# A change to a kernel

A Trainium2 kernel in raw Bass. Each change is traced through the code before it is run; then its result is given, and at the end why.

## The inputs

From the reference program:

~~~python
D_MODEL = 2048
BATCH = 1
SEQ = 256
DEPTH = 1
CHUNK = 64
D_MIX = D_MODEL
D_A = D_MIX // 2
D_B = D_MIX - D_A
GROUP_DIM = 64
N_GROUPS_A = D_A // GROUP_DIM
N_GROUPS_B = D_B // GROUP_DIM
CONV_A_WIDTH = 3
CONV_B_WIDTH = 31
D_IN = 3 * D_A + 2 * D_B
D_FF = 4 * D_MODEL
EPS = 1e-6
DEPTH_2 = 2
N_A_LAYERS = DEPTH_2 // 2
N_B_LAYERS = DEPTH_2 - N_A_LAYERS
RMS_EPS = 1e-6
E_A = D_MODEL
POOL_WINDOWS = (2, 4, 8, 16)
N_POOL_GROUPS = len(POOL_WINDOWS)
POOL_GROUP_DIM = E_A // N_POOL_GROUPS
HEAD_DIM = 128
HEADS_PER_GROUP = D_MODEL // HEAD_DIM
DILATED_PAIRS = ((128, 1), (512, 4), (2048, 16))
N_DIL_GROUPS = len(DILATED_PAIRS)
E_B = HEADS_PER_GROUP * HEAD_DIM
ROPE_THETA = 10000.0
NEG_INF = -1e30
_drawn_inputs = setup_inputs
def setup_inputs(seed=0):
    out = dict(first_inputs(seed))
    for name, value in second_inputs(seed + 1).items():
        if name != "x":
            out[name + "_2"] = value
    return out
def setup_inputs(seed=0):
    import zlib
    import numpy as np
    out = dict(_drawn_inputs(seed))
    spreads = {}
    factors = {'conv_b_bias': 2.733,
     'ln_b_gain': 5.51,
     'ln_b_bias': 6.906,
     'mix_post_gain': 3.548,
     'mlp_pre_gain': 4.074,
     'mlp_post_gain': 4.588,
     'norm_kv_2': 4.753,
     'norm_b_2': 4.571}
    for name, (base, spread) in spreads.items():
        noise = np.random.default_rng([zlib.crc32(name.encode()), seed]).standard_normal(out[name].shape)
        drawn = base * np.exp(spread * noise) if base else spread * noise
        out[name] = __import__('jax').numpy.asarray(drawn.astype(out[name].dtype))
    for name, factor in factors.items():
        out[name] = (out[name] * factor).astype(out[name].dtype)
    return out
~~~

## The kernel

This version passes the check below. Parts that the changes do not touch are left out, as marked.

~~~python
from contextlib import ExitStack
import numpy as np
import concourse.bass as bass
from concourse import mybir
from concourse.alu_op_type import AluOpType as ALU
F32 = mybir.dt.float32
F32R = mybir.dt.float32r
ACT = mybir.ActivationFunctionType
AX_X = mybir.AxisListType.X
P = 128
TOKENS = 256
HALVES = TOKENS // P
D = 2048
KT = D // P
D_A = D // 2
TILES_A = D_A // P
D_FF = 4 * D
# ... lines 18 to 20 left out
ROOT = D ** -0.5
HEADS = D // P
# ... lines 23 to 29 left out
BANK = 512
UNIT = 1024
RAW_SLOTS = 4
SPLIT_SLOTS = 8
NARROW = 256
WIDE = 512
SUPER = 1024
SUPERS = D_FF // SUPER
# ... lines 38 to 44 stand in the diff
CONV_OPS = 3 * TAPS_OUT
CONV_UNITS = 16
TAP_SLOTS = 4
ROW_CONV_B = 0
ROW_CONV_A = ROW_CONV_B + CONV_B
ROW_BIAS_B = ROW_CONV_A + CONV_A
ROW_LN_GAIN = ROW_BIAS_B + 1
ROW_LN_BIAS = ROW_LN_GAIN + 1
ROW_SCALE = ROW_LN_BIAS + 1
ROWS = ROW_SCALE + 2
class Signal:
    def __init__(self, sem):
        self.sem = sem
        self.count = 0
        self.values = {}
        self.counted = False
    def inc(self, *events, by=1):
        self.count += by
        for event in events:
            self.values[event] = self.count
        return self.sem, by
    def at(self, event):
        return self.sem, self.values[event] if self.counted else 1
# ... lines 68 to 72 left out
class Aside:
    def __init__(self):
        self.left = []
    def add(self, steps):
        self.left.append(steps)
    def begin(self, steps):
        next(steps)
        self.left.append(steps)
    def step(self):
        while self.left:
            try:
                next(self.left[0])
                return
            except StopIteration:
                self.left.pop(0)
    def finish(self):
        while self.left:
            self.step()
def run_all(steps):
    for _ in steps:
        pass
# ... lines 94 to 104 left out
        self.count = len(self.units)
        self.direct = False
        self.id = self.at = self.last = self.pair = self.bank = self.before = self.freed = None
def build(nc, t, out):
    ctx = ExitStack()
    with ctx:
        def sb(name, shape, dt=F32):
            return ctx.enter_context(nc.sbuf_tensor(name, shape, dt))
        signals = []
        def signal(name):
            signals.append(Signal(ctx.enter_context(nc.semaphore(name))))
            return signals[-1]
# ... lines 117 to 121 left out
        resid = sb("resid", [P, HALVES, D])
        wide_rows = sb("wide_rows", [P, HALVES, D])
        ident = sb("ident", [P, P])
# ... lines 125 to 133 left out
        sumsq = sb("sumsq", [P, HALVES, 8])
        rstd = sb("rstd", [P, HALVES])
# ... lines 136 to 138 left out
        value = sb("value", [P, 2, BANK])
        banks = ctx.enter_context(nc.psum_tensor("job_banks", [P, 4, BANK], F32))
        aux = ctx.enter_context(nc.psum_tensor("aux_banks", [P, 4, BANK], F32))
        raw_ready = [signal(f"raw_ready{i}") for i in range(RAW_SLOTS)]
# ... lines 143 to 145 left out
        x_ready = [signal(f"x_ready{i}") for i in range(HALVES)]
# ... lines 147 to 151 left out
        rows_turned = signal("rows_turned")
# ... lines 153 to 155 left out
        weights_turned = signal("weights_turned")
        attended = signal("attended")
        high_done = signal("high_done")
        x_high = signal("x_high")
        part_copied = signal("part_copied")
        squared = signal("squared")
        kept = signal("kept")
# ... lines 163 to 168 stand in the diff
        centred_squared = signal("centred_squared")
        deviation = signal("deviation")
        exped = signal("exped")
        weighed = signal("weighed")
        pt_copied = signal("pt_copied")
        low_done = signal("low_done")
        x_low = signal("x_low")
# ... lines 176 to 178 left out
        mean_square = signal("mean_square")
        row_scaled = signal("row_scaled")
# ... lines 181 to 192 left out
        rstd_made = signal("rstd_made")
# ... lines 194 to 202 left out
        mix_b = [j for i in range(pairs) for j in (parts_in[4][i], parts_in[3][i])]
        mix_a = [j for i in range(pairs) for j in (parts_in[1][i], parts_in[2][i], parts_in[0][i])]
        begun = [Job(w_out, 0, TILES_A, c * WIDE, True) for c in range(EARLY)]
# ... lines 206 to 233 left out
        for job in mix_b[2:] + mix_a + group_jobs:
# ... lines 235 to 237 left out
        turns = 0
        for n, job in enumerate(order):
# ... lines 240 to 257 left out
        for job in ended + proj:
            job.freed = [(squared, (job.id, half)) for half in (0, 1)]
        for job in down[0] + vals:
# ... lines 261 to 268 left out
        for i, job in enumerate(group_jobs):
# ... lines 270 to 283 left out
        squares = wide_rows[:, 1, :].rearrange("p (j n) -> p j n", j=TILES_A)
# ... lines 285 to 290 left out
        silu_gate = wide_rows[:, :, :].rearrange("p h (j n) -> p (h j) n", n=TOKENS)
        key_t = resid[:, :, :].rearrange("p h (j n) -> p (h j) n", n=TOKENS)
# ... lines 293 to 297 left out
        cos = rope[:, 0, :].unsqueeze(1).to_broadcast([P, 2, TOKENS])
        sin = rope[:, 1, :].unsqueeze(1).to_broadcast([P, 2, TOKENS])
        resid_dram = t["residual"].rearrange("(h p) n -> p h n", p=P)
        out_v = out.rearrange("b (h p) n -> p (b h) n", p=P)
        def scores_of(half):
            flat = aux[:, half:half + 2, :].rearrange("p a n -> p (a n)")[:, 0:(half + 1) * GROUPS * P]
            return flat.rearrange("p (g n) -> p g n", g=GROUPS)
# ... lines 305 to 310 stand in the diff
            return banks[:, bank, :] if bank < 4 else aux[:, bank - 2, :]
        def pair_of(job):
            return banks[:, 2 * job.pair:2 * job.pair + 2, :]
        def of_job(job):
            if job.direct:
                return bank_at(job.bank).rearrange("p (f n) -> p f n", f=2)
            return value_of(job)
# ... lines 318 to 321 left out
        def value_of(job):
            return value[:, job.pair, :].rearrange("p (f n) -> p f n", f=2)
        def parts_of_x(buf, kts, halves):
            toks = slice(halves[0] * P, (halves[-1] + 1) * P)
            return bufs[buf][:, kts, 0, toks], bufs[buf][:, kts, 1, toks]
        BOTH = (0, 1)
        def four(c):
            return slice(4 * c, 4 * c + 4)
# ... lines 330 to 342 left out
        def sync(e):
            issued = 0
            def loads(upto):
                nonlocal issued
                while issued <= min(upto, total - 1):
                    n, slot = issued, issued % RAW_SLOTS
                    src, k = units[n]
                    dst = raw[:, slot, :].rearrange("p (k n) -> p k n", k=k)
                    if n >= RAW_SLOTS:
                        e.wait_ge(*low_done.at(n - RAW_SLOTS))
                    e.dma_start(dst, src).then_inc(*raw_ready[slot].inc(n, by=16))
                    issued += 1
            def through(job):
                loads(job.last + SPLIT_SLOTS + RAW_SLOTS - 1)
            def load_row(i, name, src):
# ... lines 358 to 367 stand in the diff
                     (staging[ROW_LN_GAIN:ROW_LN_GAIN + 1, :], t["ln_b_gain"]),
                     (staging[ROW_LN_BIAS:ROW_LN_BIAS + 1, :], t["ln_b_bias"]),
                     (staging[ROW_SCALE:ROW_SCALE + 2, :], t["scale_a_2"][0].rearrange("(a n) -> a n", a=2))]
            for dst, src in small:
                e.dma_start(dst, src).then_inc(*vectors_ready.inc("vectors", by=16))
            loads(SPLIT_SLOTS + RAW_SLOTS - 2)
            through(begun[-1])
            e.wait_ge(*x_low.at(("y_a", pairs - 1)))
            e.wait_ge(*x_low.at(("y_b", pairs - 1)))
            load_row(0, "mix_post", t["mix_post_gain"][0])
            load_row(1, "mlp_pre", t["mlp_pre_gain"][0])
# ... lines 379 to 381 left out
            load_row(0, "mlp_post", t["mlp_post_gain"][0])
            e.wait_ge(*row_scaled.at(("up", 1, 3)))
            load_row(1, "norm_a", t["norm_a_2"][0])
            through(up[1][-1])
            for dst, src in ((rope[:, :, :], t["c_rope"]), (masks[:, :, :], t["c_masks"]),
                             (counts[:, :, :], t["c_counts"])):
                e.dma_start(dst, src).then_inc(*const_ready.inc("consts", by=16))
            through(grp[-1][-1])
            e.wait_ge(*x_low.at(("pooled", N_POOL - 1)))
# ... lines 391 to 393 left out
            for i in range(HALVES):
                e.wait_ge(*squared.at(("x_a", len(proj_a) - 1, i)))
                e.dma_start(resid_dram[:, i, :], resid[:, i, :]).then_inc(*spilled[i].inc("x", by=16))
# ... lines 397 to 401 left out
            e.dma_start(resid[:, :, :], resid_dram).then_inc(*reloaded.inc("x", by=16))
            through(proj_b[-1])
            for half in range(HALVES):
                for c in (2, 0, 3, 1):
                    cols = PIECES[c]
                    e.wait_ge(*(finished if c < 2 else row_scaled).at(("final", half, c)))
                    e.dma_start(out_v[:, half, cols], wide_rows[:, half, cols]).then_inc(*stored.inc("out", by=16))
            e.wait_ge(*stored.at("out"))
        def tensor(e):
            aside = Aside()
            seen = set()
            def x_there(event):
                if event is not None and event not in seen:
                    seen.add(event)
                    e.wait_ge(*x_low.at(event))
# ... lines 417 to 421 left out
            def direct_unit(job, buf, first, u, comes):
# ... lines 423 to 430 left out
                for k in range(job.per_unit):
# ... lines 432 to 435 left out
                    for f in range(2):
                        cols = slice(f * P, (f + 1) * P)
                        e.matmul(o[:, f, :], wh[:, k, cols], xh, start=kt == 0 and f == 0, stop=False)
                        e.matmul(o[:, f, :], wh[:, k, cols], xl, start=False, stop=False)
                        made = e.matmul(o[:, f, :], wl[:, k, cols], xh, start=False,
                                        stop=kt == job.tiles - 1 and f == 1)
                made.then_inc(*unit_used.inc(n))
            def narrow_unit(job, buf, first, u, halves, low_halves, comes):
                n = job.at + u
                s = n % SPLIT_SLOTS
                wh = high[:, s, :].rearrange("p (k n) -> p k n", n=NARROW)
                wl = low[:, s, :].rearrange("p (k n) -> p k n", n=NARROW)
                x = bufs[buf]
                toks = slice(halves[0] * P, (halves[-1] + 1) * P)
                low_toks = slice(low_halves[0] * P, (low_halves[-1] + 1) * P) if low_halves else None
                e.wait_ge(*(low_done.at(n) if low_halves else high_done.at(n)))
                for k in range(job.per_unit):
                    kt = u * job.per_unit + k
                    for h in sorted(set(halves) | set(low_halves)):
                        x_there(comes(first + kt, h))
                    opens = kt == 0 and halves[0] == 0
                    for f in range(2):
                        bank = 2 * job.pair + f
                        if opens:
                            bank_free(job, f)
                        o = banks[:, bank, :].rearrange("p (a n) -> p a n", a=2)
                        if len(halves) == 2:
                            o_both, rhs = banks[:, bank, :], x[:, first + kt, :, :].rearrange("p a n -> p (a n)")
                        else:
                            o_both, rhs = o[:, :, toks], x[:, first + kt, :, toks]
                        made = e.matmul(o_both, wh[:, k, f * P:(f + 1) * P], rhs, start=opens, stop=False)
                    for f in range(2 if low_halves else 0):
                        o = banks[:, 2 * job.pair + f, :].rearrange("p (a n) -> p a n", a=2)
                        made = e.matmul(o[:, 0, low_toks], wl[:, k, f * P:(f + 1) * P], x[:, first + kt, 0, low_toks],
                                        start=False, stop=kt == job.tiles - 1)
                if halves[-1] == 1:
                    made.then_inc(*unit_used.inc(n))
            def narrow(job, buf, comes, first=0):
                for u in range(job.count):
                    if job.direct:
                        direct_unit(job, buf, first, u, comes)
# ... lines 477 to 507 stand in the diff
                soon, last = BEGUN[name]
                first_pass(two, "a", by_four(name), soon)
                next(turns)
                first_pass(two, "a", by_four(name), last)
                run_all(turns)
                second_pass(two, "a", by_four(name), soon + last)
            def wide_unit(job, buf, first, u, half, opens, closes, comes):
                n = job.at + u
                s = n % SPLIT_SLOTS
                wh = high[:, s, :].rearrange("p (k n) -> p k n", n=WIDE)
                wl = low[:, s, :].rearrange("p (k n) -> p k n", n=WIDE)
                o, x = bank_at(2 * job.pair + half), bufs[buf]
                toks = slice(half * P, (half + 1) * P)
# ... lines 521 to 524 left out
                for k in range(job.per_unit):
                    kt = u * job.per_unit + k
                    x_there(comes(first + kt, half))
# ... lines 528 to 530 left out
                    made = e.matmul(o, xl, wh[:, k, :], start=False, stop=closes and kt == job.tiles - 1)
                return made
            def wide(job, buf, comes, first=0, opens=True, closes=True):
                for u in range(job.count):
                    made = wide_unit(job, buf, first, u, 0, opens, closes, comes)
                    if u == job.count - 1:
                        made.then_inc(*unit_used.inc(("half", job.id)))
                    made = wide_unit(job, buf, first, u, 1, opens, closes, comes)
                    made.then_inc(*unit_used.inc(job.at + u))
                    aside.step()
            def wide_by_half(jobs, buf, comes, first, after_first):
                for half in range(HALVES):
                    for job in jobs:
                        for u in range(job.count):
                            made = wide_unit(job, buf, first, u, half, True, True, comes)
                            if half == 1:
                                made.then_inc(*unit_used.inc(job.at + u))
                                aside.step()
                            elif u == job.count - 1:
                                made.then_inc(*unit_used.inc(("half", job.id)))
                    if half == 0:
                        aside.begin(after_first())
            def turned(name, half, pause, each=1, before=None):
                for _ in range(pause):
                    yield
                n = wide_rows[:, half, :]
                for c in range(len(PIECES)):
                    e.wait_ge(*row_scaled.at((name, half, c)))
                    if before is not None:
                        x_there((*before, c))
                    for i in range(WIDE // P):
                        k = c * (WIDE // P) + i
                        made = e.transpose(aux[:, c, i * P:(i + 1) * P], n[:, k * P:(k + 1) * P], ident[:, :])
                    made.then_inc(*rows_turned.inc((name, half, c)))
                    if pause and (c + 1) % each == 0:
                        yield
# ... lines 567 to 572 stand in the diff
                x_there(("mix", 1, 3))
                for j in range(TILES_A):
                    made = e.transpose(aux[:, 3, j * ROWS:(j + 1) * ROWS], staging[:, j * P:(j + 1) * P],
                                       ident[0:ROWS, 0:ROWS])
                made.then_inc(*features_turned.inc("features"))
            def mean_of(name, src, bank):
                e.wait_ge(*layer_normed.at(("summed", name)))
                e.matmul(aux[:, bank, 0:TOKENS], mean_ones[:, :], src, start=True, stop=True).then_inc(
                    *averaged.inc(name))
            def layer_norm():
                for _ in range(4):
                    yield
                e.wait_ge(*consts_made.at("ones"))
                mean_of("mean", squares[:, TILES_A - 1, :], 0)
                for _ in range(4):
                    yield
                mean_of("square", squares[:, 0, :], 1)
                yield
# ... lines 591 to 598 stand in the diff
                narrow(mix_b[2 * i + 1], "a", by_four("mix"))
                aside.add(convolve_pauses())
            aside.add(layer_norm())
            for job in mix_a:
                narrow(job, "a", by_four("mix"))
            def mixed_comes(k, h):
                return ("y_a", k // 2) if k < TILES_A else ("y_b", (k - TILES_A) // 2)
            for job in begun:
                if job.pair == 2:
                    x_there(("mix", 1, 2))
                    e.wait_ge(*features_made.at("features"))
                wide(job, "b", mixed_comes, 0, True, False)
            aside.finish()
            for job in ended:
                wide(job, "b", mixed_comes, TILES_A, False, True)
            def add_normed(name, half, pause):
                yield from turned(name, half, pause, 2)
# ... lines 616 to 663 left out
            def attend(head):
# ... lines 665 to 669 left out
                for half in range(HALVES):
# ... lines 671 to 677 left out
                    for g in range(GROUPS):
                        made = e.matmul(scores_of(half)[:, g, :], q[:, g, half * P:(half + 1) * P],
                                        key_t[:, head, 0:(half + 1) * P], start=True, stop=True)
                    made.then_inc(*scored.inc((head, half)))
# ... lines 682 to 686 left out
                for blk in range(3):
                    own = weights_of(min(blk, 1))[:, 0, max(blk - 1, 0) * P:max(blk, 1) * P]
                    made = e.transpose(aux[:, 3, blk * P:(blk + 1) * P], own, ident[:, :])
                made.then_inc(*weights_turned.inc(head))
                for _ in range(1 if head < HEADS - 4 else 2):
                    yield
                cols = slice(head * P, (head + 1) * P)
# ... lines 694 to 697 left out
                made = e.matmul(aux[:, 3, P:2 * P], wide_rows[:, 1, cols], pt_buf[:, 2 * P:3 * P],
                                start=False, stop=True)
                made.then_inc(*attended.inc(head))
# ... lines 701 to 723 left out
        def scalar(e):
# ... lines 725 to 727 left out
            def highs(upto):
                nonlocal highs_made
                while highs_made <= min(upto, total - 1):
                    n, r, s = highs_made, highs_made % RAW_SLOTS, highs_made % SPLIT_SLOTS
                    e.wait_ge(*raw_ready[r].at(n))
                    if n >= SPLIT_SLOTS:
                        e.wait_ge(*unit_used.at(n - SPLIT_SLOTS))
                    e.activation(high[:, s, :], raw[:, r, :], ACT.Copy).then_inc(*high_done.inc(n))
                    highs_made += 1
# ... lines 737 to 746 left out
            def part(job):
                e.wait_ge(*unit_used.at(job.last))
                part_there(job.pair)
                e.activation(part_of(job), pair_of(job)[:, :, TOKENS:2 * TOKENS], ACT.Copy).then_inc(
                    *part_copied.inc(job.id))
                part_free[job.pair] = (gathered, (job.id, 0))
            def squares_of(event, half, c, src, junk):
                e.activation(junk, src, ACT.Square, scale=ROOT, accum_out=sumsq[:, half, c:c + 1]).then_inc(*squared.inc(*event))
            def split(event, buf, kts, halves, src, scale=1.0):
                e.activation(parts_of_x(buf, kts, halves)[0], src, ACT.Copy, scale=scale).then_inc(*x_high.inc(event))
            def turned(name, half, buf, pause, each=1, free=None):
                for _ in range(pause):
                    yield
                for c in range(len(PIECES)):
                    e.wait_ge(*rows_turned.at((name, half, c)))
                    if free is not None and c == 0:
                        e.wait_ge(*unit_used.at(free))
                    split((name, half, c), buf, four(c), (half,), aux[:, c, :].rearrange("p (k n) -> p k n", n=P))
                    if pause and (c + 1) % each == 0:
                        yield
# ... lines 767 to 772 stand in the diff
            def squares_of_x(half, pieces):
# ... lines 774 to 787 stand in the diff
                e.wait_ge(*layer_normed.at(("centred", 1)))
                e.activation(squares, conv, ACT.Square).then_inc(*centred_squared.inc("all"))
                yield
                yield
                yield
                yield
                e.wait_ge(*averaged.at("square"))
                e.activation(inv, aux[:, 1, 0:TOKENS], ACT.Sqrt, bias=eps[:, 0:1]).then_inc(*deviation.inc("sqrt"))
                yield
                def split_normed(i):
                    two = slice(2 * i, 2 * i + 2)
                    e.wait_ge(*product.at(("y_b", i)))
                    split(("y_b", i), "b", slice(TILES_A + 2 * i, TILES_A + 2 * i + 2), BOTH, squares[:, two, :], 0.5)
                for i in range(pairs):
                    two = slice(2 * i, 2 * i + 2)
                    e.wait_ge(*layer_normed.at(("scaled", i)))
                    for j in (2 * i, 2 * i + 1):
                        e.activation(conv[:, j, :], conv[:, j, :], ACT.Identity, scale=column(ROW_LN_GAIN, j),
                                     bias=column(ROW_LN_BIAS, j)).then_inc(*normed.inc(j))
                    e.wait_ge(*normed.at(2 * i + 1))
                    e.activation(squares[:, two, :], conv[:, two, :], ACT.Tanh, scale=0.5).then_inc(
# ... lines 809 to 814 left out
            def convolve(i):
                tiles = (2 * i, 2 * i + 1)
                e.wait_ge(*g_made.at(i))
                if i == 0:
                    e.wait_ge(*features_made.at("features"))
# ... lines 820 to 822 left out
                for k in range(1, TAPS_OUT + 1):
# ... lines 824 to 829 left out
                    for f, j in enumerate(tiles):
                        made = e.activation(products_of(k)[:, f, :], gpad[:, j, tap:tap + TOKENS], ACT.Copy,
                                            scale=column(ROW_CONV_B + tap, j))
                    made.then_inc(*tapped.inc((i, k)))
# ... lines 834 to 837 left out
            for i in range(pairs):
# ... lines 839 to 847 left out
                e.activation(gate_tanh, of_job(gate), ACT.Tanh, scale=0.5).then_inc(*squashed.inc(("gate_b", i)))
# ... lines 849 to 853 left out
            for i in range(pairs):
# ... lines 855 to 857 left out
                if i:
                    e.wait_ge(*x_low.at(("y_a", i - 1)))
                e.activation(cvpad[:, :, CONV_A - 1:], of_job(c_job), ACT.Copy).then_inc(*kept.inc(("c", i)))
                units_of(v_job)
                for n in range(b_job.at, b_job.last + 1):
                    freed(n)
                    if n == b_job.at:
                        e.wait_ge(*product.at(("cv", i)))
                        for f in range(2):
                            e.activation(conv3[:, f, :], cvpad[:, f, 0:TOKENS], ACT.Copy,
                                         scale=column(ROW_CONV_A, 2 * i + f)).then_inc(*conv_begun.inc(("a", i, f)))
# ... lines 869 to 887 left out
            after = proj[0].at + SPLIT_SLOTS
# ... lines 889 to 910 left out
            def take_down(s, c, half):
                job, dst = down[s][c], wide_rows[:, half, PIECES[c]]
                if s == 0:
                    e.wait_ge(*unit_used.at(("half", job.id) if half == 0 else job.last))
                    e.activation(dst, banks[:, 2 * job.pair + half, :], ACT.Copy).then_inc(*kept.inc((job.id, half)))
# ... lines 916 to 939 left out
            after = down[s][2].at + SPLIT_SLOTS
# ... lines 941 to 958 left out
            for i, job in enumerate(pool_u):
# ... lines 960 to 964 left out
                if j == 0:
                    e.wait_ge(*(x_low.at(("pooled", g - 1)) if g else pads_made.at("pool")))
                e.activation(u_buf[:, 2 * j:2 * j + 2, POOL_PAD:], value_of(job), ACT.Copy).then_inc(
# ... lines 968 to 976 left out
            for kind, i, job in gates_and_groups:
# ... lines 978 to 988 left out
                e.activation(dst, value_of(job), ACT.Tanh, scale=0.5).then_inc(*squashed.inc(("pool_gate", i)))
                e.wait_ge(*product.at(("pool_gate", i)))
                for j in (2 * i, 2 * i + 1):
                    e.activation(silu_gate[:, j, :], silu_gate[:, j, :], ACT.Copy,
                                 scale=column(ROW_SCALE + j // TILES_A, j % TILES_A)).then_inc(*gate_scaled.inc(j))
# ... lines 994 to 1010 left out
            def keep_vals(c):
                job = vals[c]
                for half in range(HALVES):
                    e.wait_ge(*unit_used.at(("half", job.id) if half == 0 else job.last))
                    if c == 0:
                        e.wait_ge(*rows_turned.at(("queries", half, 3)))
                    e.activation(wide_rows[:, half, PIECES[c]], banks[:, 2 * job.pair + half, :],
                                 ACT.Copy).then_inc(*kept.inc((job.id, half)))
# ... lines 1019 to 1035 left out
            def attend(head):
# ... lines 1037 to 1045 left out
                for half in range(HALVES):
                    st, w = soft[:, half, :], weights_of(half)[:, 0, :]
                    e.wait_ge(*softened.at(("summed", head, half)))
                    e.activation(w, w, ACT.Copy, scale=st[:, 3:4]).then_inc(*weighed.inc((head, half)))
# ... lines 1050 to 1054 left out
                else:
                    e.wait_ge(*x_low.at(("grp", N_POOL - 1)))
                e.activation(pt_buf, aux[:, 3, 0:3 * P], ACT.Copy).then_inc(*pt_copied.inc(head))
# ... lines 1058 to 1075 left out
            def gated(i):
                job = gates[i]
                e.wait_ge(*gathered.at((job.id, 0)))
                e.activation(part_of(job), value_of(job), ACT.Tanh, scale=0.5).then_inc(*squashed.inc(("gate", i)))
# ... lines 1080 to 1093 left out
            def final_norm(half):
                e.wait_ge(*rstd_made.at(("final", half)))
                for c in range(2):
                    n = wide_rows[:, half, PIECES[c]]
                    e.wait_ge(*product.at(("final", half, c)))
                    e.activation(n, n, ACT.Copy, scale=rstd[:, half:half + 1]).then_inc(
# ... lines 1100 to 1109 left out
        def vector(e):
# ... lines 1111 to 1113 left out
            def lows(upto):
                nonlocal lows_made
                while lows_made <= min(upto, total - 1):
                    n, r, s = lows_made, lows_made % RAW_SLOTS, lows_made % SPLIT_SLOTS
                    e.wait_ge(*high_done.at(n))
                    e.tensor_tensor(low[:, s, :], raw[:, r, :], high[:, s, :].bitcast(F32),
                                    ALU.subtract).then_inc(*low_done.inc(n))
                    lows_made += 1
# ... lines 1122 to 1127 left out
            def gather(job):
# ... lines 1129 to 1132 left out
                e.tensor_tensor(value_of(job), pair_of(job)[:, :, 0:TOKENS], part_of(job), ALU.add).then_inc(
                    *gathered.inc((job.id, 0), (job.id, 1)))
            def split(event, buf, kts, halves, src, scale=1.0):
                hi, lo = parts_of_x(buf, kts, halves)
                e.wait_ge(*x_high.at(event))
                if scale == 1.0:
                    e.tensor_tensor(lo, src, hi.bitcast(F32), ALU.subtract).then_inc(*x_low.inc(event))
                else:
                    e.scalar_tensor_tensor(lo, src, scale, hi.bitcast(F32), ALU.mult, ALU.subtract).then_inc(
                        *x_low.inc(event))
            def mean_squares(name, half, summed):
                e.wait_ge(*squared.at(summed))
                e.wait_ge(*consts_made.at("summand"))
                e.tensor_reduce(sumsq[:, half, 7:8], sumsq[:, half, 0:len(PIECES) + 1], AX_X, ALU.add).then_inc(
                    *mean_square.inc((name, half)))
            def scale_rows(name, half, row, gain):
                h, n = resid[:, half, :], wide_rows[:, half, :]
                e.wait_ge(*rstd_made.at((name, half)))
                e.wait_ge(*row_ready[row].at(gain))
                for c, cols in enumerate(PIECES):
                    e.scalar_tensor_tensor(n[:, cols], h[:, cols], rstd[:, half:half + 1], rows[row][:, cols],
                                           ALU.mult, ALU.mult).then_inc(*row_scaled.inc((name, half, c)))
            def turned(name, half, buf, pause, each=1):
                for _ in range(pause):
                    yield
                for c in range(len(PIECES)):
                    split((name, half, c), buf, four(c), (half,), aux[:, c, :].rearrange("p (k n) -> p k n", n=P))
                    if pause and (c + 1) % each == 0:
                        yield
            e.memset(eps[:, :], EPS).then_inc(*consts_made.inc("eps"))
# ... lines 1163 to 1182 stand in the diff
                    for f in range(2):
                        j = 2 * i + f
                        if pauses_before(k, f):
                            yield
                        if k == 1:
                            e.wait_ge(*conv_begun.at(j))
                        else:
                            e.wait_ge(*conv_b_done.at(("sum", i, k - 1)))
                        e.scalar_tensor_tensor(conv[:, j, :], gpad[:, j, k:k + TOKENS], column(ROW_CONV_B + k, j),
                                               conv[:, j, :], ALU.mult, ALU.add).then_inc(*conv_b_done.inc((j, k)))
# ... lines 1193 to 1196 left out
                    e.tensor_tensor(conv[:, two, :], conv[:, two, :], products_of(k), ALU.add).then_inc(
                        *conv_b_done.inc(("sum", i, k)))
                yield
            def add_tiles(name, step, dst, a, b):
                e.tensor_tensor(squares[:, dst, :], a, b, ALU.add).then_inc(*layer_normed.inc((step, name)))
                e.wait_ge(*layer_normed.at((step, name)))
            def layer_norm():
# ... lines 1204 to 1213 left out
                for i in range(2):
                    part = conv[:, i * TILES_A // 2:(i + 1) * TILES_A // 2, :]
                    e.tensor_tensor(part, part, mean, ALU.subtract).then_inc(*layer_normed.inc(("centred", i)))
# ... lines 1217 to 1228 left out
                def scale_normed(i):
                    two = slice(2 * i, 2 * i + 2)
                    e.tensor_tensor(conv[:, two, :], conv[:, two, :], inv_twice, ALU.mult).then_inc(
                        *layer_normed.inc(("scaled", i)))
                def gate_normed(i):
                    two = slice(2 * i, 2 * i + 2)
                    e.wait_ge(*squashed.at(("y_b", i)))
                    e.scalar_tensor_tensor(squares[:, two, :], squares[:, two, :], 1.0, conv[:, two, :],
                                           ALU.add, ALU.mult).then_inc(*product.inc(("y_b", i)))
                def split_normed(i):
                    two = slice(2 * i, 2 * i + 2)
# ... lines 1240 to 1248 left out
            for i in range(pairs):
                gate, val = mix_b[2 * i:2 * i + 2]
                units_of(gate)
                if i == 0:
                    e.wait_ge(*features_turned.at("features"))
                    f = aux[:, 3, 0:TILES_A * ROWS].rearrange("p (a b) -> p a b", a=TILES_A)
                    for lo, hi, scale in ((ROW_CONV_B, ROW_CONV_A, 0.5), (ROW_CONV_A, ROW_SCALE, 1.0),
                                          (ROW_SCALE, ROWS, 0.5)):
                        e.tensor_scalar(feature[:, :, lo:hi], f[:, :, lo:hi], scale, None, ALU.mult).then_inc(
                            *features_made.inc("features"))
                    e.wait_ge(*row_scaled.at(("mix", 1, 3)))
# ... lines 1260 to 1271 left out
                e.scalar_tensor_tensor(gpad[:, 2 * i:2 * i + 2, CONV_B - 1:], gate_tanh, 1.0, of_job(val),
                                       ALU.add, ALU.mult).then_inc(*g_made.inc(i))
                aside.add(convolve(i))
            aside.add(layer_norm())
            def convolve_a(i):
                for k in range(1, CONV_A):
                    for f in range(2):
# ... lines 1279 to 1283 left out
                        e.scalar_tensor_tensor(conv3[:, f, :], cvpad[:, f, k:k + TOKENS],
                                               column(ROW_CONV_A + k, j), conv3[:, f, :],
                                               ALU.mult, ALU.add).then_inc(*conv_a_done.inc((j, k)))
            for i in range(pairs):
# ... lines 1288 to 1292 left out
                e.tensor_tensor(cvpad[:, :, CONV_A - 1:], cvpad[:, :, CONV_A - 1:], of_job(v_job),
                                ALU.mult).then_inc(*product.inc(("cv", i)))
# ... lines 1295 to 1301 left out
                e.tensor_tensor(conv3, of_job(b_job), conv3, ALU.mult).then_inc(*product.inc(("y_a", i)))
# ... lines 1303 to 1308 left out
            def take_normed(c, job, half):
                e.wait_ge(*unit_used.at(("half", job.id) if half == 0 else job.last))
                if c == 0 and half == 0:
                    e.wait_ge(*row_ready[0].at("mix_post"))
                    e.wait_ge(*x_high.at(("y_b", pairs - 1)))
                e.tensor_tensor(wide_rows[:, half, PIECES[c]], bank_at(2 * job.pair + half), rows[0][:, PIECES[c]],
                                ALU.mult).then_inc(*taken.inc((job.id, half)))
# ... lines 1316 to 1319 left out
            def add_normed(name, half, summed, meanwhile, last=None):
# ... lines 1321 to 1323 left out
                e.wait_ge(*rstd_made.at(((name, "post"), half)))
                for c, cols in enumerate(PIECES):
                    own = n[:, cols] if last is None or c < 3 else last
                    e.scalar_tensor_tensor(h[:, cols], own, rstd[:, half:half + 1], h[:, cols],
                                           ALU.mult, ALU.add).then_inc(*residual_added.inc((name, half, c)))
# ... lines 1329 to 1338 left out
            after = proj[0].at + SPLIT_SLOTS
# ... lines 1340 to 1352 left out
            def take_up(s, c):
# ... lines 1354 to 1357 left out
                e.scalar_tensor_tensor(v, v, 0.0, v, ALU.max, ALU.mult).then_inc(*product.inc(("z", s, c)))
# ... lines 1359 to 1361 left out
            def add_down(s, c, half):
                job, dst = down[s][c], wide_rows[:, half, PIECES[c]]
                if s > 0:
# ... lines 1365 to 1368 left out
                    e.tensor_tensor(dst, dst, banks[:, 2 * job.pair + half, :], ALU.add).then_inc(
                        *taken.inc((job.id, half)))
            def scale_down(s, c, half):
                dst = wide_rows[:, half, PIECES[c]]
                if s == SUPERS - 1:
                    e.wait_ge(*squared.at(("down", half, c)))
                    e.wait_ge(*row_ready[0].at("mlp_post"))
                    e.tensor_tensor(dst, dst, rows[0][:, PIECES[c]], ALU.mult).then_inc(
# ... lines 1377 to 1399 left out
            after = down[s][2].at + SPLIT_SLOTS
# ... lines 1401 to 1412 left out
            e.tensor_tensor(value[:, 1, :], wide_rows[:, 1, PIECES[3]], rows[0][:, PIECES[3]], ALU.mult).then_inc(
# ... lines 1414 to 1420 left out
            def window_means(g, window):
                src, shift, spare = u_buf, 1, [sum_a, sum_b]
                e.wait_ge(*kept.at(("u", (g + 1) * jobs_g - 1)))
                if g:
                    e.wait_ge(*x_low.at(("pooled", g - 1)))
                while shift < window:
                    dst = spare[0]
                    e.tensor_tensor(dst[:, :, POOL_PAD:], src[:, :, POOL_PAD:],
                                    src[:, :, POOL_PAD - shift:POOL_PAD - shift + TOKENS], ALU.add).then_inc(
# ... lines 1430 to 1603 left out
            def take_gained(c, half):
                cols = PIECES[c]
# ... lines 1606 to 1685 left out
~~~

## The check

Each version is built for the chip and then run in the instruction-level simulator with its race detector on. The run must end, and the outputs must be finite and agree with the reference within bounds. A version can fail by a data race, a semaphore race, a deadlock, NaN or inf, wrong values, a read of memory that it has not written, or a refusal by the build. The simulator fills memory that was never written with NaN and refuses most reads of bytes that still belong to an earlier tile. The race detector takes semaphore waits and drains, with what follows from them, as order. Queue order serves between TensorE's matmuls and transposes, except in the row-tile case below; on another engine it does not order a compute instruction's write after an earlier compute instruction's read, whatever the distance. It also counts as data races, when nothing orders them, two engines on one PSUM bank and 32-partition quadrant, reads included; two matmuls from different row tiles of one tiling mode into one bank and quadrant; and two Pool instructions in which different Q7 cores both read or both write the same 16 partitions, the cores being counted from each operand's start partition. A wait on an engine's compute instruction covers its earlier compute instructions. Most reads of SBUF or PSUM bytes last written under another tensor's name are refused, padding included.

## Change 1, to the kernel above

~~~diff
--- before.py
+++ after.py
@@ -38,7 +38,7 @@
 Z_TILES = SUPER // P
 PIECES = [slice(c, c + WIDE) for c in range(0, D, WIDE)]
 EARLY = 3
-LATE = 1
+MIX_BEGUN = (0, 1, 2, 3)
 BEGUN = {"up": ((0, 4, 1, 2, 3), (5,)), "pool": ((0, 4, 1, 2), (3,))}
 MASKED = -1e30
 TAPS_OUT = 15
@@ -163,6 +163,9 @@
         conv_begun = signal("conv_begun")
         tapped = signal("tapped")
         normed = signal("normed")
+        gain_ready = signal("gain_ready")
+        gain_turned = signal("gain_turned")
+        gain_kept = signal("gain_kept")
         finished = signal("finished")
         squashed = signal("squashed")
         gate_scaled = signal("gate_scaled")
@@ -305,6 +308,7 @@
         def weights_of(half):
             lo = half * GROUPS * P
             return e_flat[:, lo:lo + (half + 1) * GROUPS * P].rearrange("p (g n) -> p g n", g=GROUPS)
+        gain_rows, gain_columns = value[0:KT, 0, 0:P], value[:, 1, 0:KT]
         def column(row, j):
             return feature[:, j, row:row + 1]
         def bank_at(bank):
@@ -358,10 +362,9 @@
                 e.dma_start(rows[i], src.partition_broadcast(P)).then_inc(*row_ready[i].inc(name, by=16))
             x_in = t["x"][0].rearrange("(h p) n -> p h n", p=P)
             e.dma_start(resid[:, 0, :], x_in[:, 0, :]).then_inc(*x_ready[0].inc("x", by=16))
-            load_row(0, "mix_pre", t["mix_pre_gain"][0])
-            loads(RAW_SLOTS - 1)
+            loads(RAW_SLOTS - 2)
             e.dma_start(resid[:, 1, :], x_in[:, 1, :]).then_inc(*x_ready[1].inc("x", by=16))
-            loads(SPLIT_SLOTS - 1)
+            loads(RAW_SLOTS)
             small = [(staging[ROW_CONV_B:ROW_CONV_B + CONV_B, :], t["conv_b_w"][0]),
                      (staging[ROW_CONV_A:ROW_CONV_A + CONV_A, :], t["conv_a_w"][0]),
                      (staging[ROW_BIAS_B:ROW_BIAS_B + 1, :], t["conv_b_bias"]),
@@ -477,31 +480,19 @@
                     else:
                         narrow_unit(job, buf, first, u, BOTH, BOTH, comes)
                     aside.step()
-            def narrow_by_half(two, buf, comes, between, after=None):
-                def low_later(job, u):
-                    return job is two[1] or u >= job.count - LATE
-                for job in two:
-                    for u in range(job.count):
-                        narrow_unit(job, buf, 0, u, (0,), () if low_later(job, u) else (0,), comes)
-                        aside.step()
-                between()
-                for job in two:
-                    for u in range(job.count):
-                        narrow_unit(job, buf, 0, u, (1,), BOTH if low_later(job, u) else (1,), comes)
-                        aside.step()
-                    if after is not None and job is two[0]:
-                        after()
             def first_pass(two, buf, comes, order):
                 for i in order:
                     job, u = two[i // two[0].count], i % two[0].count
                     narrow_unit(job, buf, 0, u, (0,), (), comes)
                     aside.step()
-            def second_pass(two, buf, comes, begun):
+            def second_pass(two, buf, comes, begun, after=None):
                 for j, job in enumerate(two):
                     for u in range(job.count):
                         halves = (1,) if j * job.count + u in begun else BOTH
                         narrow_unit(job, buf, 0, u, halves, BOTH, comes)
                         aside.step()
+                    if after is not None and job is two[0]:
+                        after()
             def narrow_past_norm(two, name):
                 turns = turned(name, 1, 1, 2, (name, 0))
                 next(turns)
@@ -567,6 +558,8 @@
             def by_four(name):
                 return lambda k, h: (name, h, k // 4)
             e.wait_ge(*ident_ready.at("ident"))
+            e.wait_ge(*gain_ready.at("mix_pre"))
+            e.transpose(banks[:, 3, 0:KT], gain_rows, ident[0:KT, 0:KT]).then_inc(*gain_turned.inc("mix_pre"))
             run_all(turned("mix", 0, 1))
             def features():
                 e.wait_ge(*vectors_ready.at("vectors"))
@@ -591,8 +584,14 @@
                 yield
                 for _ in range(pairs):
                     yield
-            aside.begin(turned("mix", 1, 7, 4, ("mix", 0)))
-            narrow_by_half(mix_b[0:2], "a", by_four("mix"), aside.finish, features)
+            turns = turned("mix", 1, 1, 2, ("mix", 0))
+            next(turns)
+            e.wait_ge(*gain_kept.at("mix_pre"))
+            first_pass(mix_b[0:2], "a", by_four("mix"), MIX_BEGUN[:-1])
+            next(turns)
+            first_pass(mix_b[0:2], "a", by_four("mix"), MIX_BEGUN[-1:])
+            run_all(turns)
+            second_pass(mix_b[0:2], "a", by_four("mix"), MIX_BEGUN, features)
             aside.add(convolve_pauses())
             for i in range(1, pairs):
                 narrow(mix_b[2 * i], "a", by_four("mix"))
@@ -767,6 +766,8 @@
             def turned_piece(name, half, c):
                 e.wait_ge(*rows_turned.at((name, half, c)))
                 split((name, half, c), "a", four(c), (half,), aux[:, c, :].rearrange("p (k n) -> p k n", n=P))
+            e.dma_start(gain_rows, t["mix_pre_gain"][0].rearrange("(a n) -> a n", a=KT)).then_inc(
+                *gain_ready.inc("mix_pre", by=16))
             e.dma_start(ident[:, :], t["c_ident"]).then_inc(*ident_ready.inc("ident", by=16))
             e.wait_ge(*consts_made.at("ones"))
             e.activation(rstd[:, 0:1], mean_ones[:, 0:1], ACT.Tanh).then_inc(*squashed.inc("table"))
@@ -774,14 +775,33 @@
                 e.wait_ge(*x_ready[half].at("x"))
                 for c, cols in tuple(enumerate(PIECES))[pieces]:
                     squares_of([("mix", half, c)], half, c, resid[:, half, cols], wide_rows[:, half, cols])
+            def turned_with_gain(half, c):
+                e.wait_ge(*rows_turned.at(("mix", half, c)))
+                for i in range(WIDE // P):
+                    k = c * (WIDE // P) + i
+                    high_of_x = parts_of_x("a", slice(k, k + 1), (half,))[0]
+                    e.activation(high_of_x, aux[:, c:c + 1, i * P:(i + 1) * P], ACT.Copy,
+                                 scale=gain_columns[:, k:k + 1]).then_inc(*x_high.inc(("mix", half, c, i)))
             squares_of_x(0, slice(0, 2))
+            e.wait_ge(*gain_turned.at("mix_pre"))
+            e.activation(gain_columns, banks[:, 3, 0:KT], ACT.Copy).then_inc(*gain_kept.inc("mix_pre"))
             highs(0)
-            for n, _ in enumerate(turned("mix", 0, "a", 1)):
-                if n > 0:
-                    highs(min(n, RAW_SLOTS - 1))
-            squares_of_x(1, slice(0, 4))
+            e.wait_ge(*gain_kept.at("mix_pre"))
+            turned_with_gain(0, 0)
+            highs(1)
+            turned_with_gain(0, 1)
+            highs(2)
+            turned_with_gain(0, 2)
+            squares_of_x(1, slice(0, 2))
+            turned_with_gain(0, 3)
+            highs(RAW_SLOTS - 1)
+            turned_with_gain(1, 0)
+            highs(RAW_SLOTS)
+            turned_with_gain(1, 1)
+            turned_with_gain(1, 2)
+            highs(RAW_SLOTS + 1)
+            turned_with_gain(1, 3)
             highs(SPLIT_SLOTS - 1)
-            run_all(turned("mix", 1, "a", 0))
             def layer_norm():
                 for _ in range(4):
                     yield
@@ -1163,20 +1183,45 @@
             e.memset(sumsq[:, :, len(PIECES):len(PIECES) + 1], EPS).then_inc(*consts_made.inc("summand"))
             e.memset(mean_ones[:, :], 1.0 / D_A).then_inc(*consts_made.inc("ones"))
             e.wait_ge(*squashed.at("table"))
-            e.wait_ge(*x_ready[0].at("x"))
-            for c in (2, 3):
-                x = resid[:, 0, PIECES[c]]
-                e.tensor_tensor_reduce(wide_rows[:, 0, PIECES[c]], x, x, 1.0 / D, 0.0, ALU.mult, ALU.add,
-                                       sumsq[:, 0, c:c + 1]).then_inc(*mean_square.inc(("mix", 0, c)))
-            e.wait_ge(*mean_square.at(("mix", 0, 3)))
+            def squares_of_x(half, pieces):
+                e.wait_ge(*x_ready[half].at("x"))
+                for c in pieces:
+                    x = resid[:, half, PIECES[c]]
+                    e.tensor_tensor_reduce(wide_rows[:, half, PIECES[c]], x, x, 1.0 / D, 0.0, ALU.mult, ALU.add,
+                                           sumsq[:, half, c:c + 1]).then_inc(*mean_square.inc(("mix", half, c)))
+                e.wait_ge(*mean_square.at(("mix", half, pieces[-1])))
+            def scaled_by_norm(half):
+                e.wait_ge(*rstd_made.at(("mix", half)))
+                for c, cols in enumerate(PIECES):
+                    e.tensor_scalar(wide_rows[:, half, cols], resid[:, half, cols], rstd[:, half:half + 1], None,
+                                    ALU.mult).then_inc(*row_scaled.inc(("mix", half, c)))
+            def turned_with_gain(half, c):
+                for i in range(WIDE // P):
+                    k = c * (WIDE // P) + i
+                    hi, lo = parts_of_x("a", slice(k, k + 1), (half,))
+                    e.wait_ge(*x_high.at(("mix", half, c, i)))
+                    made = e.scalar_tensor_tensor(lo, aux[:, c:c + 1, i * P:(i + 1) * P], gain_columns[:, k:k + 1],
+                                                  hi.bitcast(F32), ALU.mult, ALU.subtract)
+                made.then_inc(*x_low.inc(("mix", half, c)))
+            squares_of_x(0, (2, 3))
             mean_squares("mix", 0, ("mix", 0, 1))
-            scale_rows("mix", 0, 0, "mix_pre")
-            for n, _ in enumerate(turned("mix", 0, "a", 1)):
-                lows(min(n, RAW_SLOTS - 1))
-            mean_squares("mix", 1, ("mix", 1, 3))
-            scale_rows("mix", 1, 0, "mix_pre")
-            lows(RAW_SLOTS)
-            run_all(turned("mix", 1, "a", 0))
+            scaled_by_norm(0)
+            e.wait_ge(*gain_kept.at("mix_pre"))
+            turned_with_gain(0, 0)
+            lows(0)
+            turned_with_gain(0, 1)
+            squares_of_x(1, (2, 3))
+            turned_with_gain(0, 2)
+            mean_squares("mix", 1, ("mix", 1, 1))
+            turned_with_gain(0, 3)
+            scaled_by_norm(1)
+            turned_with_gain(1, 0)
+            lows(1)
+            turned_with_gain(1, 1)
+            lows(2)
+            turned_with_gain(1, 2)
+            lows(3)
+            turned_with_gain(1, 3)
             def convolve(i):
                 two = slice(2 * i, 2 * i + 2)
                 for k in range(1, TAPS_OUT + 1):
~~~

### Trace

1. The hunks, in order.
- `LATE` gives way to `MIX_BEGUN = (0, 1, 2, 3)`.
- New semaphores `gain_ready`, `gain_turned`, `gain_kept`.
- `gain_rows = value[0:KT, 0, 0:P]` ([16,128]) and `gain_columns = value[:, 1, 0:KT]` ([128,16]).
- Sync: the `mix_pre` row load goes; `loads(2)`, x half 1, `loads(4)`.
- TensorE: `narrow_by_half` goes; `second_pass` gains `after`.
- TensorE: transpose of `gain_rows` into `banks[:, 3, 0:16]`.
- TensorE: mix start rewritten with `first_pass` and `second_pass`.
- ScalarE: DMA of the gain into `gain_rows`.
- ScalarE: `turned_with_gain` per 128-column block of `aux[:, c]`; copy of bank 3 into `gain_columns`; new `highs` order.
- VectorE: `squares_of_x`, `scaled_by_norm`, `turned_with_gain`; new `lows` order.

2. Gain path. The DMA `gain_rows <- "(a n) -> a n", a=KT` puts gain[128a+n] at partition a, column n, and increments `gain_ready` by 16. TensorE waits on it, then transposes with `ident[0:16, 0:16]` into [128,16], so column k holds gain[128k+p]. ScalarE waits on `gain_turned`, copies, and increments `gain_kept`. ScalarE, VectorE and TensorE each wait on `gain_kept`. All bytes are written under the name `value` before they are read. TensorE's first matmul into `banks` comes after `e.wait_ge(*gain_kept.at("mix_pre"))`, which frees bank 3. The operands are legal: an fp32 transpose into PSUM, and an SBUF [128,1] scale pointer.

3. ScalarE `turned_with_gain(0, 0)`. It waits on `rows_turned ("mix",0,0)`, then issues four activations with no wait between them. For i = 0..3 they read `aux[:, 0:1, 0:128]`, `128:256`, `256:384` and `384:512`. All four lie in aux bank 0 (512 fp32, one 2 KiB bank) on all 128 partitions. Each increments `x_high` separately. These are the first `x_high` increments in ScalarE's program, so the values are 1, 2, 3, 4.

4. VectorE `turned_with_gain(0, 0)`. For i = 0, `e.wait_ge(*x_high.at(("mix", half, c, i)))` waits for 1, then `scalar_tensor_tensor` reads `aux[:, 0:1, 0:128]`. Does anything order this read against ScalarE's activation i = 1, which reads columns 128:256 of the same bank?
- VectorE's wait at value 1 covers ScalarE's i = 0 and earlier instructions, not i = 1.
- ScalarE's i = 1 has no wait before it.
- The printed `highs` waits only on `raw_ready` and `unit_used`, and it sits outside the loop.
- VectorE's earlier waits (`squared`, `rstd_made`, `gain_kept`) precede these activations or concern other work. `rstd_made ("mix",0)` is needed before `rows_turned`, so it cannot follow activation 1.

The pair is unordered in both directions. The Trainium skill, "PSUM — Partial Sum Buffer", states that two engines on one bank and quadrant collide, read against read included, even on disjoint columns. The check counts this case as a data race.

5. The old `split` read the whole bank `aux[:, c, :]` in one ScalarE activation, and VectorE waited for that event before its own read, so the two were ordered. The new per-block events remove this order. The same gap holds for i = 1 and 2 against later blocks, for c = 0..3 and both halves. For i = 3 the wait covers all four ScalarE reads, so only that trip is closed. Last case, (1,3): `x_high` values 29..32 on aux bank 3, with the same pattern.

6. Deadlock check up to that point.
- Sync issues x0, units 0..2, x1, unit 3, then unit 4 waits on `low_done(0)`.
- ScalarE runs the squares (0, pieces 0,1), the gain copy and `highs(0)`.
- VectorE runs the squares of pieces 2,3, `mean_squares` on `squared ("mix",0,1)` and `scaled_by_norm(0)`. The producer of `rstd_made` is left out.
- TensorE transposes the gain, then `turned("mix",0,1)`.

Nothing waits in a cycle, so the bank 0 reads are reached.

7. Later ordering.
- `squares_of_x(1, slice(0, 2))` increments `squared ("mix",1,1)` before ScalarE (0,3). VectorE's `mean_squares("mix",1,…)` follows VectorE (0,2), which needs only ScalarE (0,2). No cycle.
- ScalarE `highs(4)` after (1,0) needs unit 4, hence `low_done(0)`, issued after VectorE (0,0).
- `highs(5)` needs `low_done(1)`, issued after VectorE (1,0). Sync first issues the small DMAs without waits, then `loads(10)`, where unit 5 waits on that value.
- TensorE `first_pass` uses `low_halves=()`, so it waits on `high_done` 0..2 and `x_low` of half 0 (assuming `mix_b[0]` starts at unit 0; the ordering lines are left out). `turned(…,1,2,…)` with pause 1: the first `next` only pauses, the second turns c = 0,1, and `run_all` turns c = 2,3.
- Unit 3 needs `highs(3)`, placed after ScalarE (0,3) and before (1,0).
- ScalarE (1,2) needs TensorE past unit 3, which holds.
- `highs(7)` needs `low_done(3)`, issued before VectorE (1,3).

No cycle appears in the printed lines.

8. Reuse of aux by half 1. `x_there(("mix",0,c))` waits on `x_low`, incremented on VectorE's last block i = 3. That covers VectorE's earlier blocks and, through `x_high` i = 3, all ScalarE reads of bank c. `features` waits on `("mix",1,3)` likewise.

9. PSUM flags in the passes. `opens = kt == 0 and halves[0] == 0`. Units 0..3 are begun on half 0. A job whose unit 0 is begun opens in the first pass, and its half-1 matmul with `start=False` finds the bits cleared and overwrites. A job not begun opens with BOTH in the second pass. `job.count` is left out; either split works.

10. Removed waits. `row_ready[0] "mix_pre"` goes with `scale_rows`, and no `scale_rows` reads row 0 before the `mix_post` load now. Junk writes to `wide_rows[:, 1]` by ScalarE (pieces 0,1) precede `scaled_by_norm(1)` through `squared`, `mean_square` and `rstd_made`. VectorE's own pieces 2,3 are followed by a wait on `mean_square`. Later overwrites of `value[:, 1]` follow jobs that waited on `x_low ("mix",1,·)`; those lines are partly left out.

11. Arithmetic. hi = round(aux·gain) and lo = aux·gain − hi, with the gain per partition after the transpose. This equals x·rstd·gain, which is correct. `scalar_tensor_tensor` has one PSUM input, and its SBUF scalar and `hi` both start at partition 0, which is legal.

12. Weighing. The build shows no illegal operand, and the printed lines hold no deadlock. The first fault is the unordered ScalarE and VectorE reads of aux bank 0 in `turned_with_gain(0, 0)`, repeated on every bank and half. The missing order does not depend on the schedule, so the race detector is expected to report a PSUM bank conflict early in the run.

Verdict before the run: it fails with a data race (chance of passing: 6 in 100).

### Result

The version failed with a data race.

~~~text
PsumBankConflict: PSUM bank conflict (core 0): DVE READ(aux_banks) and the earlier Activation READ(aux_banks) both use PSUM bank 4, partitions 0-31, and nothing orders them: the earlier instruction is Activation instruction #11 and engine DVE is only synchronized with Activation instructions through #8.
Prior Instruction I-1506 : ACT Activation out=[dt.float32r@act_a_set+1536:[[8192, 128], [1, 128]]] in=[dt.float32@aux_banks_set+384:[[2048, 128], [1, 128]], 0, dt.float32@value_set+515:[[1024, 128], [1, 1]], 0] func=ActivationFunctionType.Copy  update:S[x_high]++1
Current Instruction I-4806 : DVE TensorScalarPtr wait:S[x_high]>=1 out=[dt.float32r@act_a_set+256:[[8192, 128], [1, 128]]] in=[dt.float32@aux_banks_set:[[2048, 128], [1, 128]], dt.float32@value_set+512:[[1024, 128], [1, 1]], dt.float32@act_a_set:[[8192, 128], [1, 128]]] op0=AluOpType.mult reverse0=False op1=AluOpType.subtract reverse1=False apply_transpose=False is_tensor_scalar_addr=False is_scalar_tensor_tensor=True is_tensor_tensor_scan=False negate_second_output=False 
~~~

## Trying a fix

Steps 4 and 5 found this fault. DVE I-4806, released by `x_high` >= 1, reads `aux_banks` columns 0 to 127 in PSUM bank 4, while Activation I-1506, from offset 384, is block i = 3. The repair must order all four ScalarE reads before VectorE's first, for every `c` and half.

~~~diff
--- before.py
+++ after.py
@@ -1197,8 +1197,8 @@
                                     ALU.mult).then_inc(*row_scaled.inc(("mix", half, c)))
             def turned_with_gain(half, c):
+                e.wait_ge(*x_high.at(("mix", half, c, WIDE // P - 1)))
                 for i in range(WIDE // P):
                     k = c * (WIDE // P) + i
                     hi, lo = parts_of_x("a", slice(k, k + 1), (half,))
-                    e.wait_ge(*x_high.at(("mix", half, c, i)))
                     made = e.scalar_tensor_tensor(lo, aux[:, c:c + 1, i * P:(i + 1) * P], gain_columns[:, k:k + 1],
                                                   hi.bitcast(F32), ALU.mult, ALU.subtract)
~~~

The wait for block 3 covers ScalarE's earlier blocks, so both engines' reads of each aux bank are ordered, and TensorE's refill still waits on `x_low`. ScalarE has no wait between the four blocks, and VectorE already needed block 3 before leaving the function, so no new cycle arises. Counts stay the same. The remaining risk is a second fault in left-out lines, such as later uses of `value` or the `rstd_made` producer, hidden by this early stop. Chance of passing: 84 in 100.

The patched version passed the check.

The run confirms that one wait on ScalarE's block 3 orders the reads and that no second fault shows in the simulator; the patched version was not run on a chip. The patch cures the fault and gives up only the overlap that collided. "The repair must order all four ScalarE reads before VectorE's first" is too strong: alternating the engines block by block with waits both ways would also order them.

## Why change 1 failed

The rule stands in the check and in the Trainium skill, "PSUM — Partial Sum Buffer": two engines on one bank and quadrant collide, read against read included, even at disjoint columns. Before the change, `split` read the bank in one activation and VectorE waited for it. A chip would be harmed where the reads overlap: the page reports `PSUM_COLLISION`, status 1004 and wrong data for colliding readers (not run here).

The trace in hindsight. Step 4 decided it, and step 5 extended it to the other banks and half. Step 4 tested block 1; the message names block 3, which is unordered for the same reason. Steps 6, 7, 9 and 10 rested partly on left-out lines: the producer of `rstd_made`, the first unit of `mix_b[0]`, `job.count`, and later writes to `value[:, 1]`. The patched version differs from the failing one only in VectorE's `x_high` wait, so its pass settles those doubts for the simulator.

To carry over. When one ScalarE read of a PSUM bank is split into column blocks and VectorE reads the same bank, check that every VectorE read of the bank is ordered against every ScalarE read of it in the same quadrant, whatever the columns. One wait on ScalarE's last block before VectorE's first read is the simplest way.
